# A change to a kernel

A Trainium2 kernel in raw Bass. Each change is traced through the code before it is run; then its result is given, and at the end why.

## The inputs

From the reference program:

~~~python
D_MODEL = 1024
BATCH = 1
SEQ = 256
DEPTH = 2
N_A_LAYERS = DEPTH // 2
N_B_LAYERS = DEPTH - N_A_LAYERS
N_DENSE = (DEPTH + 1) // 2
N_MOE = DEPTH // 2
RMS_EPS = 1e-6
A_HEADS = 4
A_INNER = D_MODEL
A_HEAD_DIM = A_INNER // A_HEADS
A_CONV = 4
A_CHUNK = 64
B_HEADS = 16
B_HEAD_DIM = D_MODEL // B_HEADS
B_KV_GROUPS = 4
B_REP = B_HEADS // B_KV_GROUPS
CMP_LEN = 32
CMP_STRIDE = 16
CMP_HIDDEN = 256
SEL_BLOCK = 64
SEL_TOPN = 16
WINDOW = 512
NSA_Q_BLOCK = 32
FORCED_SCORE = 1e4
FFN_DENSE = 2816
N_EXPERTS = 8
TOP_K = 2
FFN_EXPERT = 3584
FFN_TOKEN_BLOCK = 128
kernel_name = "yoco_mlstm_nsa_moe_block"
_drawn_inputs = setup_inputs
def setup_inputs(seed: int = 0) -> dict:
    key = jax.random.key(seed)
    ks = jax.random.split(key, 24)
    f32 = jnp.float32
    def nrm(k, shape, s):
        return jax.random.normal(k, shape, f32) * s
    D = D_MODEL
    HD = B_HEADS * B_HEAD_DIM
    GD = B_KV_GROUPS * B_HEAD_DIM
    i_bias = nrm(ks[4], (N_A_LAYERS, A_HEADS), 0.1)
    f_bias = jnp.linspace(3.0, 6.0, A_HEADS, dtype=f32)[None, :] + nrm(ks[5], (N_A_LAYERS, A_HEADS), 0.1)
    return {
        "x": nrm(ks[0], (BATCH, SEQ, D), 1.0),
        "norm_mix": 1.0 + nrm(ks[1], (DEPTH, D), 0.02),
        "norm_ffn": 1.0 + nrm(ks[2], (DEPTH, D), 0.02),
        "a_w_in": nrm(ks[3], (N_A_LAYERS, D, 4 * A_INNER + 2 * A_HEADS), D ** -0.5),
        "a_b_gate": jnp.concatenate([i_bias, f_bias], axis=-1),
        "a_conv": nrm(ks[6], (N_A_LAYERS, A_CONV, 2 * A_INNER), A_CONV ** -0.5),
        "a_norm_h": 1.0 + nrm(ks[7], (N_A_LAYERS, A_INNER), 0.02),
        "a_w_out": nrm(ks[8], (N_A_LAYERS, A_INNER, D), A_INNER ** -0.5),
        "norm_kv": 1.0 + nrm(ks[9], (D,), 0.02),
        "b_w_kv": nrm(ks[10], (D, 6 * GD), D ** -0.5),
        "b_cmp_pos": nrm(ks[11], (CMP_LEN, 2, B_HEAD_DIM), 0.02),
        "b_cmp_w1": nrm(ks[12], (2, CMP_LEN * B_HEAD_DIM, CMP_HIDDEN), (CMP_LEN * B_HEAD_DIM) ** -0.5),
        "b_cmp_w2": nrm(ks[13], (2, CMP_HIDDEN, B_HEAD_DIM), CMP_HIDDEN ** -0.5),
        "b_w_q": nrm(ks[14], (N_B_LAYERS, D, HD + 3 * B_HEADS), D ** -0.5),
        "b_b_gate": nrm(ks[15], (N_B_LAYERS, 3 * B_HEADS), 0.02),
        "b_w_out": nrm(ks[16], (N_B_LAYERS, HD, D), HD ** -0.5),
        "f_w_gu": nrm(ks[17], (N_DENSE, D, 2 * FFN_DENSE), D ** -0.5),
        "f_w_down": nrm(ks[18], (N_DENSE, FFN_DENSE, D), FFN_DENSE ** -0.5),
        "m_router": nrm(ks[19], (N_MOE, D, N_EXPERTS), D ** -0.5),
        "m_w_gu": nrm(ks[20], (N_MOE, N_EXPERTS, D, 2 * FFN_EXPERT), D ** -0.5),
        "m_w_down": nrm(ks[21], (N_MOE, N_EXPERTS, FFN_EXPERT, D), FFN_EXPERT ** -0.5),
        "norm_final": 1.0 + nrm(ks[22], (D,), 0.02),
    }
def setup_inputs(seed=0):
    import zlib
    import numpy as np
    out = dict(_drawn_inputs(seed))
    spreads = {}
    factors = {'norm_kv': 2.724, 'b_cmp_pos': 3.321, 'b_b_gate': 5.025, 'norm_final': 2.824}
    for name, (base, spread) in spreads.items():
        noise = np.random.default_rng([zlib.crc32(name.encode()), seed]).standard_normal(out[name].shape)
        drawn = base * np.exp(spread * noise) if base else spread * noise
        out[name] = __import__('jax').numpy.asarray(drawn.astype(out[name].dtype))
    for name, factor in factors.items():
        out[name] = (out[name] * factor).astype(out[name].dtype)
    return out
~~~

## The kernel

This version passes the check below. Parts that the changes do not touch are left out, as marked.

~~~python
import concourse.bass as bass
from concourse import mybir
from contextlib import ExitStack
P = 128
D, T = 1024, 256
NT, KD = T // P, D // P
HA, DA = 4, 256
HB, DB, G, R = 16, 64, 4, 4
NC_, CL, CS = 15, 32, 16
CH = 256
FD, NE, FE = 2816, 8, 3584
EPS = 1e-6
# ... lines 13 to 15 left out
SLOT = 2048
RAW, EXTRA, SPLIT = 8, 4, 4
# ... lines 18 to 23 left out
XW = 2 * 16 * G * NC_ + 12
XM = G * NC_ + 12
AHEAD = 3
MOE_AHEAD = 5
SC = 4
TURN = 4
C_GAIN = 0
C_CONV = C_GAIN + 56
# ... lines 32 to 37 left out
C_END = C_WS + KD * WS
def trunk(nc, x, packed, wts, moe, norm_ffn1, norm_final, out):
# ... lines 40 to 44 left out
    def sb(name, shape, dt=F32, at=None):
# ... lines 46 to 48 left out
        if at is None:
            at = edge[0]
# ... lines 51 to 53 left out
    w_hi, _ = sb("w_hi", [P, SPLIT, SLOT], FR)
    w_lo, _ = sb("w_lo", [P, RAW, SLOT], FR, raw_at)
    xs, _ = sb("xs", [P, NT, D])
    xn, xn_at = sb("xn", [P, NT, D])
    ht_hi, ht_at = sb("ht_hi", [P, KD, T], FR)
    ht_lo, _ = sb("ht_lo", [P, KD, T], FR)
# ... lines 60 to 62 left out
    pk, pk_at = sb("pk", [P, C_END])
# ... lines 64 to 67 left out
    ident, ident_at = sb("ident", [P, P])
# ... lines 69 to 82 left out
    kt, _ = sb("kt", [P, 2, G, T], F32, o); o += 2 * G * T * 4
    vv, _ = sb("vv", [P, NT, 2, G * DB], F32, o); o += NT * 2 * G * DB * 4
# ... lines 85 to 96 left out
    xc_hi, _ = sb("xc_hi", [P, XW], FR, ct_at)
    xc_lo, _ = sb("xc_lo", [P, XW], FR, sg_at)
    hid, _ = sb("hid", [G * NC_, 2, CH], F32, small_at)
# ... lines 100 to 117 left out
    hk_hi, hk_at = sb("hk_hi", [P, KD, T], FR)
    hk_lo, _ = sb("hk_lo", [P, KD, T], FR)
# ... lines 120 to 143 left out
    B = [ctx.enter_context(nc.psum_tensor(f"bank{i}", [P, 512], F32)) for i in range(8)]
    def sem(name):
        return ctx.enter_context(nc.semaphore(name))
    landed = [sem(f"landed{i}") for i in range(RING)]
    s_hi, s_lo, s_used, s_hh = sem("hi_ready"), sem("lo_ready"), sem("slot_used"), sem("half_hi_ready")
# ... lines 149 to 155 left out
    s_sq, s_rstd, s_xn = sem("squares_summed"), sem("rstd_ready"), sem("xn_ready")
    s_xt, s_hth, s_htl = sem("transposed"), sem("ht_hi_ready"), sem("ht_lo_ready")
# ... lines 158 to 163 left out
    s_qka, s_conv = sem("tap_applied"), sem("conv_done")
    s_v, s_vc, s_o, s_oc = sem("v_product"), sem("v_copied"), sem("o_product"), sem("o_gated")
    s_s, s_p, s_num, s_den, s_hs = sem("scores"), sem("weighted"), sem("numerator"), sem("inv_den"), sem("h_scaled")
# ... lines 167 to 173 stand in the diff
    s_qc = sem("q_copied")
    s_ng, s_ngb, s_nge = sem("nsa_gates"), sem("nsa_gates_biased"), sem("nsa_gates_exp")
    s_cs, s_cb, s_ce, s_cp = sem("cmp_scores"), sem("cmp_biased"), sem("cmp_exp"), sem("cmp_probs")
# ... lines 177 to 189 left out
    s_gab, s_grb, s_gtb, s_gb = sem("b_gathered"), sem("b_gathered_copied"), sem("b_gathered_transposed"), sem("b_rows_ready")
    s_bsilu, s_bact = sem("b_silu_done"), sem("b_act_done")
# ... lines 192 to 199 stand in the diff
        return moe[e, s // 2, :, :].rearrange("e p n -> p (e n)")
    def splits_before(n):
# ... lines 202 to 218 left out
            return hi_free(n + i * (2 * JOB_SLOTS))
        return i * (2 * JOB_SLOTS) + (hi_free(n + 4 * JOB_SLOTS) - 4 * JOB_SLOTS)
# ... lines 221 to 227 stand in the diff
            return place(n)
        r = max((n - N0 - UP_SLOTS) // ROUND, 0)
# ... lines 230 to 240 left out
        before = newest.get(b)
# ... lines 242 to 263 left out
    def slot_lo(n):
        b = buffer(n)
        return w_lo[:, b, :] if b < RAW else more_lo[(b - RAW) // 2][:, b % 2, :]
    def weights(buf, n, b):
        at = w_hi[:, hi_order(n) % SPLIT, :] if buf is w_hi else slot_raw(n) if buf is raw else slot_lo(n)
        return at.rearrange("p (a b) -> p a b", b=b)
# ... lines 270 to 273 left out
        return FIRST_T if i == 0 else 1 - FIRST_T
    def conv_bank(s, b):
# ... lines 276 to 281 stand in the diff
        else:
            engine.wait_ge(s_used, n + 1)
# ... lines 284 to 293 left out
    def _(sp):
        def load(n, src, i=0):
            if n >= RAW:
                sp.wait_ge(s_used, freed(i, n))
            sp.dma_start(slot_raw(n), src).then_inc(landed[lander(n)], 16)
        def load_pair(n, src, i=0):
            sp.wait_ge(s_used, freed(i, n + 1))
# ... lines 301 to 303 left out
        for n in range(N0):
            load(n, wts[n, :, :])
            if n == 0:
                sp.dma_start(pk[:], packed).then_inc(s_pk, 16)
# ... lines 308 to 314 left out
        def phase_loads(i, first, up, down):
            n = first
            for c in range(DOWN_SLOTS // 2):
# ... lines 318 to 321 left out
                if up is None and c == DOWN_SLOTS // 2 - 1:
                    load(n, job_slot(bass.ds(down, 1), UP_SLOTS + 2 * c), i)
                    sp.wait_ge(s_used, freed(i, n + 1))
                    sp.dma_start(slot_raw(n + 1), job_slot(bass.ds(down, 1), UP_SLOTS + 2 * c + 1)).then_inc(s_end, 16)
# ... lines 326 to 341 left out
        sp.wait_ge(s_used, rounds * (2 * JOB_SLOTS) + (N0 + UP_SLOTS + JOB_SLOTS))
        sp.dma_start(gfb[:], norm_final.partition_broadcast(P).rearrange("p a d -> p (a d)")).then_inc(s_gfb, 16)
        for n in range(4):
# ... lines 345 to 347 left out
            sp.dma_start(out[0, t * P:(t + 1) * P, w], xn[:, t, w]).then_inc(s_out, 16)
# ... lines 349 to 430 left out
    def _(act):
        a = nc.scalar.activation
        done = [0]
        def split_to(m):
            while done[0] <= min(m, N0 - 1 + TURN):
                n = done[0]
                act.wait_ge(landed[lander(n)], landing(0, n))
                if n >= SPLIT:
                    act.wait_ge(s_used, n - SPLIT + 1)
                a(w_hi[:, n % SPLIT, :], slot_raw(n), ACT.Copy).then_inc(s_hi, 1)
                done[0] += 1
# ... lines 442 to 449 left out
        def square(i, t, updates=None, dst=xn):
            if updates is not None:
                act.wait_ge(s_xu, updates + 2 * (t + 1))
            else:
                act.wait_ge(s_x[t], 16)
            a(dst[:, t, :], xs[:, t, :], ACT.Square, accum_out=stats[:, 4 * i + t:4 * i + t + 1]).then_inc(s_sq, 1)
        def squares(i, updates=None, dst=xn):
            for t in range(NT):
                square(i, t, updates, dst)
        def tile_high(t, gain, base, banks, pairs=range(4)):
            for b in pairs:
                act.wait_ge(s_xt, base + 4 * t + b + 1)
                for k in (2 * b, 2 * b + 1):
                    ins = a(ht_hi[:, k, t * P:(t + 1) * P], B[banks[b]][:, (k % 2) * P:(k % 2 + 1) * P], ACT.Copy,
                            scale=pk[:, C_GAIN + 8 * gain + k:C_GAIN + 8 * gain + k + 1])
                ins.then_inc(s_hth, 1)
        def ht_high(p, gain, base, dst=ht_hi, banks=(0, 1, 2, 3)):
            for b in range(4):
                act.wait_ge(s_xt, base + b + 1)
                if p == 4:
                    act.wait_ge(s_htl, 24 + 2 * b + 2)
                for k in (2 * b, 2 * b + 1):
                    a(dst[:, k, :], B[banks[b]][:, (k % 2) * 256:(k % 2) * 256 + 256], ACT.Copy,
                      scale=pk[:, C_GAIN + 8 * gain + k:C_GAIN + 8 * gain + k + 1]).then_inc(s_hth, 1)
# ... lines 474 to 477 left out
        a(ws_hi[:, :, 0:WS], pk[:, C_WS:C_END].rearrange("p (k n) -> p k n", k=KD), ACT.Copy).then_inc(s_wshi, 1)
        def softplus():
            act.wait_ge(s_lnx, 1)
            a(rows[:, 2, :], rows[:, 2, :], ACT.Exp, scale=-1.0).then_inc(s_ac, 1)
            act.wait_ge(s_ac, 1)
            a(rows[:, 2, :], rows[:, 2, :], ACT.Ln, bias=consts[0:4, 1:2]).then_inc(s_lnd, 1)
        def em_rows():
            act.wait_ge(s_rows, 1)
            a(rows[:, 7, :], rows[:, 6, :], ACT.Exp, scale=-1.0).then_inc(s_rows, 1)
            act.wait_ge(s_cols, 1)
            a(small[:, 16:32], B[5][:, 0:16], ACT.Copy).then_inc(s_colc, 1)
        for s in range(8):
            split_to(s + AHEAD)
            act.wait_ge(s_used, QK0 + s + 1)
            for b in (0, 1):
                blk = 2 * s + b
                a(qk[:, blk, :], conv_bank(s, b)[:, 0:T], ACT.Copy,
                  scale=pk[:, C_CONV + 4 * blk + 3:C_CONV + 4 * blk + 4]).then_inc(s_qka, 1)
# ... lines 496 to 505 left out
        for c in range(2):
            split_to(V0 + 2 * c + 1 + AHEAD)
            for t in range(NT):
                tile_ready(act, s_v, c, t, V0 + 2 * c + 1)
                a(va[:, t, 2 * c:2 * c + 2, 0:DA], B[2 + t - 2 * c][:, :].rearrange("p (h d) -> p h d", h=2),
                  ACT.Copy).then_inc(s_vc, 1)
# ... lines 512 to 515 left out
        def head_out(h):
            act.wait_ge(s_den, h + 1)
            for t in range(NT):
                a(xn[:, t, h * DA:(h + 1) * DA], num_banks(h)[t][:, 0:DA], ACT.Copy,
                  scale=stats[:, 52 + t:53 + t]).then_inc(s_hs, 1)
# ... lines 521 to 545 left out
        def act_high(bank, dst, n):
            act.wait_ge(s_tp, n)
            a(dst, bank, ACT.Copy).then_inc(s_tph, 1)
# ... lines 549 to 551 left out
        for c in range(6):
            n = FF0 + 4 * c
            width = 512 if c < 5 else 256
            split_to(n + (1 if c < 5 else 0) + AHEAD)
            for t in range(NT):
# ... lines 557 to 559 left out
                act.wait_ge(s_rstd, NT + t + 1)
                a(sg[:, t, 0:width], B[t][:, 0:width], ACT.Silu, scale=stats[:, 6 + t:7 + t]).then_inc(s_silu, 1)
            if c:
# ... lines 563 to 576 stand in the diff
                a(ct[64:128, i, 0::2, 0:T - 1], lower[:, :, 1:T], ACT.Copy).then_inc(s_kva, 1)
            else:
                a(kt[0:64, i - 2, 0::2, :], lower, ACT.Copy).then_inc(s_kva, 1)
                a(kt[64:128, i - 2, 0::2, :], lower, ACT.Copy).then_inc(s_kva, 1)
            if i == 2:
                act.wait_ge(s_xf, 2)
                act.wait_ge(s_const, 3)
                a(xc_hi[:], xf[:], ACT.Copy).then_inc(s_xch, 1)
        def q_copied(i):
            split_to(Q_SLOT[i] + AHEAD)
            act.wait_ge(s_used, Q_SLOT[i] + 1)
            a(qt[:, 2 * i:2 * i + 2, :], B[i % 2][:, :].rearrange("p (b t) -> p b t", b=2), ACT.Copy,
              scale=DB ** -0.5).then_inc(s_qc, 1)
        q_copied(0)
        q_copied(1)
# ... lines 592 to 598 stand in the diff
        act.wait_ge(s_hidt, 1)
        a(hidt[:].rearrange("p c h n -> p (c h n)"), B[4][:, 0:4 * G * NC_], ACT.Copy).then_inc(s_hidc, 1)
        act.wait_ge(s_ngb, 2)
        a(gat[:].rearrange("p t n -> p (t n)"), gat[:].rearrange("p t n -> p (t n)"), ACT.Exp, scale=-1.0).then_inc(s_nge, 1)
        q_copied(3)
        act.wait_ge(s_w2, 1)
        for odd in range(2):
            rows_ = slice(64 * odd, 64 * odd + 64)
            a(kc[rows_, :, 32 * odd:32 * odd + NC_], B[5][rows_, 0:G * NC_].rearrange("p (g n) -> p g n", g=G),
              ACT.Copy).then_inc(s_kc, 1)
        for r in range(R):
# ... lines 610 to 618 stand in the diff
        def cmp_t(t):
            act.wait_ge(s_ct, t + 1)
            a(pct[:, cmp_tile(t), :], B[7][:, :], ACT.Copy).then_inc(s_ctc, 1)
# ... lines 622 to 627 left out
        def head_t(n):
# ... lines 629 to 633 left out
            a(ptg[grp % 2][:, 0:blocks, n % R, :], B[(3, 6)[n % 2]][:, 0:blocks * P].rearrange("p (b q) -> p b q", b=blocks),
              ACT.Copy).then_inc(s_atc, 1)
        def group_high(grp):
            t, g = ORDER[grp]
            act.wait_ge(s_av, grp + 1)
            for odd in range(2):
                a(ht_hi[64 * odd:64 * odd + 64, 2 * g:2 * g + 2, t * P:(t + 1) * P],
                  B[4 + grp % 2][0:64, :].rearrange("p (k o q) -> p o k q", k=2, o=2)[:, odd, :, :],
                  ACT.Copy).then_inc(s_aoh, 1)
        head_exp(0)
        for n in range(2 * HB):
            first = sc[:, n % SC, 0:P * (head(n)[0] + 1)]
            act.wait_ge(s_cf, n + 1)
            a(first, first, ACT.Copy, scale=coef[:, 0, n:n + 1]).then_inc(s_sca, 1)
# ... lines 648 to 651 left out
            if n:
                head_t(n - 1)
            if n in (4, 12):
# ... lines 655 to 662 stand in the diff
        group_high(2 * G - 2)
        split_to(BO0 + 3)
        group_high(2 * G - 1)
# ... lines 666 to 678 stand in the diff
        act.wait_ge(s_le, 1)
        a(rt[:, 2, :], rt[:, 1, :], ACT.Exp).then_inc(s_lex, 1)
        split_to(N0 + 2)
        split_to(N0 - 1 + TURN)
        def gathered_rows(h, bank, a_job):
            act.wait_ge(s_ga, a_job * 2 + (h + 1))
            a(rows_g[:, h * 512:(h + 1) * 512], bank[:, :], ACT.Copy).then_inc(s_gr, 1)
        def gathered_high(h, bank, a_job):
            act.wait_ge(s_gt, a_job * 2 + (h + 1))
            a(ht_hi[:, 2 * h:2 * h + 2, :].rearrange("p k (o t) -> p (k o) t", o=2),
              bank[:, :].rearrange("p (k t) -> p k t", k=4), ACT.Copy).then_inc(s_gah, 1)
        def rows_b_copied(bank, b_job):
            act.wait_ge(s_gab, b_job + 1)
            a(rows_b[:], bank[:, :], ACT.Copy).then_inc(s_grb, 1)
        def gathered_b(bank, b_job):
            act.wait_ge(s_gtb, b_job + 1)
            a(xb[:].rearrange("p (o k) t -> p o k t", o=2), bank[:, :].rearrange("p (k o t) -> p o k t", k=4, o=2),
              ACT.Copy).then_inc(s_gb, 1)
        def places_copied(job, k):
            act.wait_ge(s_gs, job + 1)
            a(gcol[:, k:k + 1], B[6][:, 2 * P:2 * P + 1], ACT.Copy).then_inc(s_gc, 1)
            a(selt[:, k, :], B[6][:, 0:2 * P], ACT.Copy).then_inc(s_sgc, 1)
# ... lines 701 to 705 left out
        def phase(i, first, up, up_plus, down, gather, gather_job):
# ... lines 707 to 709 left out
            def split(m):
                while nxt[0] <= min(m, length - 1 + (TURN if gather is not None else 0)):
                    n = first + nxt[0]
                    if is_split(n):
                        act.wait_ge(landed[lander(n)], landing(i, n))
                        act.wait_ge(s_used, hi_freed(i, n))
                        a(w_hi[:, hi_order(n) % SPLIT, :], slot_raw(n), ACT.Copy).then_inc(s_hi, 1)
                    nxt[0] += 1
            def used(m):
                act.wait_ge(s_used, i * (2 * JOB_SLOTS) + (first + m + 1))
            def high_a(c, plus):
                act.wait_ge(s_tp, (i + plus) * 7 + (11 + c + 1))
                a(at_hi[:, 4 * c * P:(4 * c + 4) * P], B[4 + c % 2][:, :], ACT.Copy).then_inc(s_tph, 1)
            def silu_b(c):
                if c >= 2:
                    act.wait_ge(s_bact, i * 7 + (c - 1))
                a(sgb[:, c % 2, :], B[0][:, 0:256], ACT.Silu).then_inc(s_bsilu, 1)
            def turned_b(c):
                act.wait_ge(s_bt, i * 7 + (c + 1))
                src = B[4 + c % 2][:, 0:256].rearrange("p (b o t) -> p o b t", b=2, o=2)
                a(at_b[:, 4 * c:4 * c + 4, :].rearrange("p (o b) t -> p o b t", o=2), src, ACT.Copy).then_inc(s_bat, 1)
            for m in range(DOWN_SLOTS):
# ... lines 732 to 736 left out
                last = up_slot(c, h, 1, paired)
                split(min(last + MOE_AHEAD, length + 1) if paired else last + AHEAD)
                if up == 0 and h == 0:
                    used(last)
                    act.wait_ge(s_mul, (i + up_plus) * 7 + (12 + c))
                    a(sg[:, 0, :], B[0][:, :], ACT.Silu).then_inc(s_silu, 1)
# ... lines 743 to 765 left out
            if down is not None:
                act.wait_ge(s_gc, i * 2 + (down + 1))
# ... lines 768 to 798 left out
    def _(dve):
        v = nc.vector
        done, ch = [0], [0]
        def split_to(m):
            while done[0] <= min(m, N0 - 1 + TURN):
                n = done[0]
                dve.wait_ge(s_hi, n + 1)
                v.tensor_tensor(slot_lo(n), slot_raw(n), w_hi[:, n % SPLIT, :].bitcast(F32),
                                ALU.subtract).then_inc(s_lo, 1)
                done[0] += 1
# ... lines 809 to 819 left out
        def normed_tile(i, t):
            dve.wait_ge(s_rstd, NT * i + t + 1)
            v.tensor_scalar(xn[:, t, :], xs[:, t, :], stats[:, 4 * i + 2 + t:4 * i + 3 + t], None,
                            ALU.mult).then_inc(s_xn, 1)
        def normed(i):
            for t in range(NT):
                normed_tile(i, t)
        def tile_low(p, t, gain, banks, pairs=range(4)):
# ... lines 828 to 835 left out
        def ht_low(p, gain, hi=ht_hi, lo=ht_lo, banks=(0, 1, 2, 3), pairs=range(4)):
            for b in pairs:
                dve.wait_ge(s_hth, 8 * p + 2 * b + 2)
                for k in (2 * b, 2 * b + 1):
                    v.scalar_tensor_tensor(lo[:, k, :], B[banks[b]][:, (k % 2) * 256:(k % 2) * 256 + 256],
                                           pk[:, C_GAIN + 8 * gain + k:C_GAIN + 8 * gain + k + 1],
                                           hi[:, k, :].bitcast(F32), ALU.mult, ALU.subtract).then_inc(s_htl, 1)
        def residual(stage, banks, last_slot, parts=range(4)):
            for n in parts:
                b = banks[n]
                t, half = divmod(n, 2)
                if n < 3:
                    dve.wait_ge(s_y, 3 * stage + n + 1)
                else:
                    dve.wait_ge(s_used, last_slot + 1)
                xv = xs[:, t, half * 512:(half + 1) * 512]
                v.tensor_tensor(xv, xv, B[b][:, :], ALU.add).then_inc(s_xu, 1)
        normed(0)
        dve.wait_ge(s_hi, 1)
        first = slice(0, SLOT // 2), slice(SLOT // 2, SLOT)
        v.tensor_tensor(slot_lo(0)[:, first[0]], slot_raw(0)[:, first[0]], w_hi[:, 0, first[0]].bitcast(F32), ALU.subtract).then_inc(s_half0, 1)
        ht_low(0, 0, pairs=(0, 1))
        v.tensor_tensor(slot_lo(0)[:, first[1]], slot_raw(0)[:, first[1]], w_hi[:, 0, first[1]].bitcast(F32), ALU.subtract).then_inc(s_lo, 1)
        done[0] += 1
        ht_low(0, 0, pairs=(2, 3))
# ... lines 861 to 897 left out
        v.tensor_tensor(ws_hi[:, :, WS:WS + NE], small_weights[:, :, 64:64 + NE], ws_hi[:, :, 64:64 + NE].bitcast(F32),
                        ALU.subtract).then_inc(s_wslo, 1)
# ... lines 900 to 906 left out
        def weighted(h):
# ... lines 908 to 911 left out
            v.scalar_tensor_tensor(pd[:, h % 2, :], B[4 + h % 2][:, 0:384], DA ** -0.5, wd[:, h, :],
                                   ALU.mult, ALU.mult).then_inc(s_p, 1)
# ... lines 914 to 930 left out
        for b in range(2):
            dve.wait_ge(s_hr, b + 1)
            for t in range(NT):
                dve.wait_ge(s_oc, 2 * b + t + 1)
                for h in (2 * b, 2 * b + 1):
# ... lines 936 to 939 left out
                    if h == 3:
                        dve.wait_ge(s_dc, ch[0])
                        ins.then_inc(s_xn, 1)
# ... lines 943 to 955 left out
        def dense_low(c):
            for b in range(2 if c < 5 else 1):
                dve.wait_ge(s_tph, 2 * c + b + 1)
                dst = slice((4 * c + 2 * b) * T, (4 * c + 2 * b + 2) * T)
                v.tensor_tensor(at_lo[:, dst], B[4 + b][:, :], at_hi[:, dst].bitcast(F32), ALU.subtract).then_inc(s_tpl, 1)
        for c in range(6):
            n = FF0 + 4 * c
            width = 512 if c < 5 else 256
            split_to(n + (1 if c < 5 else 0) + AHEAD)
            if c:
                dense_low(c - 1)
            split_to(n + (3 if c < 5 else 1) + AHEAD)
            for t in range(NT):
                tile_ready(dve, s_u, c, t, n + (3 if c < 5 else 1))
                dve.wait_ge(s_silu, 2 * c + t + 1)
                if c:
                    dve.wait_ge(s_tp, 2 * c)
# ... lines 973 to 983 stand in the diff
                dve.wait_ge(s_kvd, 2 * c + 2)
                dst = xf[:, 960 * c:960 * c + 960].rearrange("p (j n) -> p j n", j=16)
                for g in range(G):
                    src = ct[:, c, g, :]
                    blocks = bass.AP(src.tensor, src.offset, [list(src.ap[0]), [2, 16], [CS, NC_]])
                    pos = pk[:, C_POS + 16 * c:C_POS + 16 * c + 16].rearrange("p (j o) -> p j o", o=1).broadcast_to([P, 16, NC_])
                    ins = v.tensor_tensor(dst[:, :, g * NC_:(g + 1) * NC_], blocks, pos, ALU.add)
                    if g == G - 1:
# ... lines 992 to 994 left out
                        ins.then_inc(s_dc, 1)
                        ch[0] += 1
# ... lines 997 to 1003 stand in the diff
            else:
                v.tensor_copy(kt[0:64, i - 2, 1::2, :], upper).then_inc(s_kvd, 1)
                v.tensor_copy(kt[64:128, i - 2, 1::2, :], upper).then_inc(s_kvd, 1)
# ... lines 1007 to 1009 left out
        v.tensor_tensor(xc_lo[:], xf[:], xc_hi[:].bitcast(F32), ALU.subtract).then_inc(s_xf, 1)
        split_to(Q_SLOT[2] + AHEAD)
        dve.wait_ge(s_ng, 1)
        for n, col in enumerate((8, 36)):
            v.tensor_tensor(gat[:, :, 24 * n:24 * n + 24],
                            B[2][:, T:T + 2 * WS].rearrange("p (t n) -> p t n", t=2)[:, :, col:col + 24],
                            pk[:, C_BG + 24 * n:C_BG + 24 * n + 24].rearrange("p (o n) -> p o n", o=1)
# ... lines 1017 to 1022 left out
        def cmp_bias(t):
# ... lines 1024 to 1029 left out
            v.tensor_tensor(p, p, cmx[:, 0, :].rearrange("p (h o) -> p h o", o=1).broadcast_to([P, HB, NC_]),
                            ALU.subtract).then_inc(s_cb, 1)
# ... lines 1032 to 1037 left out
        def cmp_probs(t):
# ... lines 1039 to 1043 left out
            v.tensor_tensor(p, p, cmx[:, 1, :].rearrange("p (h o) -> p h o", o=1).broadcast_to([P, HB, NC_]),
                            ALU.mult).then_inc(s_cp, 1)
# ... lines 1046 to 1057 left out
        def head_scale(n):
# ... lines 1059 to 1062 left out
            v.tensor_tensor(coef[:, :, n:n + 1], coef[:, :, n:n + 1],
                            gat[:, t, 3 * h + 1:3 * h + 3].rearrange("p (b o) -> p b o", o=1), ALU.mult).then_inc(s_cf, 1)
            dve.wait_ge(s_cf, n + 1)
            last = sc[:, n % SC, lk:2 * lk]
            v.tensor_scalar(last, last, coef[:, 1, n:n + 1], None, ALU.mult).then_inc(s_scd, 1)
        def group_low(grp):
            t, g = ORDER[grp]
            dve.wait_ge(s_aoh, 2 * grp + 2)
            for odd in range(2):
                dst = (slice(64 * odd, 64 * odd + 64), slice(2 * g, 2 * g + 2), slice(t * P, (t + 1) * P))
                v.tensor_tensor(ht_lo[dst], B[4 + grp % 2][0:64, :].rearrange("p (k o q) -> p o k q", k=2, o=2)[:, odd, :, :],
                                ht_hi[dst].bitcast(F32), ALU.subtract).then_inc(s_aol, 1)
# ... lines 1075 to 1233 left out
        def phase(i, first, up, up_plus, down, gather, gather_job):
# ... lines 1235 to 1260 left out
            for m in range(DOWN_SLOTS):
# ... lines 1262 to 1264 left out
                last = up_slot(c, h, 1, paired)
# ... lines 1266 to 1316 left out
        for t in range(NT):
            inv = stats[:, 18 + t:19 + t]
            dve.wait_ge(s_rstd, 4 * NT + t + 1)
            for half in range(2):
                w = slice(half * 512, half * 512 + 512)
                v.scalar_tensor_tensor(xn[:, t, w], xs[:, t, w], inv, gfb[:, w], ALU.mult, ALU.mult).then_inc(s_fin, 1)
    @block.tensor
    def _(pe):
        mm = nc.tensor.matmul
        def mm3(out_, sh, sl, mh, ml, first, last):
            mm(out_, sh, mh, start=first, stop=False)
            mm(out_, sh, ml, start=False, stop=False)
            return mm(out_, sl, mh, start=False, stop=last)
        def wait_slot(n, i=None):
            pe.wait_ge(s_lo, (n if i is None else i * JOB_SLOTS + n) + 1)
        def transposed(p, xn_count, banks=(0, 1, 2, 3)):
            for t in range(NT):
                pe.wait_ge(s_xn, xn_count - NT + t + 1)
                for k in range(KD):
                    ins = nc.tensor.transpose(B[banks[k // 2]][:, (k % 2) * 256 + t * P:(k % 2) * 256 + (t + 1) * P],
                                              xn[:, t, k * P:(k + 1) * P], ident[:])
                    if t == NT - 1 and k % 2:
                        ins.then_inc(s_xt, 1)
        def turned_tile(t, xn_count, banks):
            pe.wait_ge(s_xn, xn_count)
            for k in range(KD):
                ins = nc.tensor.transpose(B[banks[k // 2]][:, (k % 2) * P:(k % 2 + 1) * P], xn[:, t, k * P:(k + 1) * P], ident[:])
                if k % 2:
                    ins.then_inc(s_xt, 1)
        def turned_x(t, stage, halves, banks):
            for h in halves:
                pe.wait_ge(s_xu, 4 * stage + 2 * t + h + 1)
                for k in range(4 * h, 4 * h + 4):
                    ins = nc.tensor.transpose(B[banks[k // 2]][:, (k % 2) * P:(k % 2 + 1) * P], xs[:, t, k * P:(k + 1) * P],
                                              ident[:])
                    if k % 2:
                        ins.then_inc(s_xt, 1)
        def fresh_tile(p, t, k):
            pe.wait_ge(s_htl, 8 * p + 4 * t + k // 2 + 1)
        def fresh_k(fresh, k, n=1):
            if fresh is not None:
                pe.wait_ge(s_htl, 8 * fresh + k + n)
        def hth(k, t):
            return ht_hi[:, k, t * P:(t + 1) * P]
        def htl(k, t):
            return ht_lo[:, k, t * P:(t + 1) * P]
        def features(n, bank, fresh=None, hi=ht_hi, lo=ht_lo):
            wait_slot(n)
            for b in range(2):
                for k in range(KD):
                    if b == 0:
                        fresh_k(fresh, k)
                    ins = mm3(bank[:, b * 256:b * 256 + 256], weights(w_hi, n, 256)[:, k, b * P:(b + 1) * P],
                              weights(w_lo, n, 256)[:, k, b * P:(b + 1) * P], hi[:, k, :], lo[:, k, :],
                              k == 0, k == KD - 1)
            ins.then_inc(s_used, 1)
        def wide(n, b, banks, kt0, nkt, first, last, sem_, hi=hth, lo=htl, fresh=None):
# ... lines 1374 to 1382 left out
            ins.then_inc(s_used, 1)
        def down(n, banks, kt0, first, last, hi=hth, lo=htl, fresh=None):
            wait_slot(n)
            fresh_k(fresh, kt0, 2)
            for t in range(NT):
                for half in range(2):
                    for k in range(2):
                        w = slice(half * 512, half * 512 + 512)
                        ins = mm3(B[banks[2 * t + half]][:, :], hi(kt0 + k, t), lo(kt0 + k, t),
                                  weights(w_hi, n, 1024)[:, k, w], weights(w_lo, n, 1024)[:, k, w],
                                  first and k == 0, last and k == 1)
# ... lines 1394 to 1400 stand in the diff
                        if t == 0 and half == 0:
                            wait_slot(n + s)
                        if fresh is not None and half == 0:
                            fresh_tile(fresh, t, kt0 + 2 * s)
# ... lines 1405 to 1411 stand in the diff
                            ins.then_inc(s_used, 1)
                        elif last and s == 1:
                            ins.then_inc(s_y, 1)
                        if (t, half, s) in turns:
                            turns[(t, half, s)]()
        def small_features(bank, fresh=None):
            for k in range(KD):
                fresh_k(fresh, k)
                ins = mm3(bank[0:WS, 0:T], ws_hi[:, k, 0:WS], ws_lo[:, k, :], ht_hi[:, k, :], ht_lo[:, k, :],
                          k == 0, k == KD - 1)
            return ins
        def small_tokens(bank, src):
# ... lines 1424 to 1437 left out
        ins.then_inc(s_used, 1)
# ... lines 1439 to 1459 left out
        def scores(h):
# ... lines 1461 to 1465 left out
            bank = B[4 + h % 2]
# ... lines 1467 to 1501 left out
        def first_gates():
            for t in range(NT):
                for half in range(2):
                    wait_slot(FF0 + half)
                    for k in range(4):
                        kt = 4 * half + k
# ... lines 1508 to 1510 left out
                    if t == 1:
                        ins.then_inc(s_used, 1)
# ... lines 1513 to 1516 left out
        def dense_t(c):
            pe.wait_ge(s_mul, 2 * c + 2)
            for b in range(2 if c < 5 else 1):
                if c:
                    pe.wait_ge(s_tpl, 2 * (c - 1) + b + 1)
# ... lines 1522 to 1546 left out
        dense_t(5)
        def ath(k, t):
            return at_hi[:, k * T + t * P:k * T + (t + 1) * P]
# ... lines 1550 to 1565 stand in the diff
            if c == 0:
                pe.wait_ge(s_xf, 3)
            for half in range(2):
                n = W10 + 2 * c + half
                wait_slot(n)
# ... lines 1571 to 1577 stand in the diff
        pe.wait_ge(s_qc, 1)
        features(Q_SLOT[2], B[0])
        pe.wait_ge(s_sfc, 1)
        small_tokens(B[2], sc[0:WS, 2, 0:T]).then_inc(s_ng, 1)
        pe.wait_ge(s_hid, 2)
        pe.wait_ge(s_kva, 8)
        pe.wait_ge(s_kvd, 8)
        for c in range(2):
            for hb in range(2):
                ins = nc.tensor.transpose(B[4][:, (2 * c + hb) * 60:(2 * c + hb) * 60 + 60],
                                          hid[:, c, hb * P:(hb + 1) * P], ident[0:G * NC_, 0:G * NC_])
        ins.then_inc(s_hidt, 1)
        pe.wait_ge(s_qc, 2)
        features(Q_SLOT[3], B[1])
        pe.wait_ge(s_hidc, 1)
        w2 = pk[:, C_W2:C_W2 + 256].rearrange("p (c h d) -> p c h d", c=2, h=2)
        for top in (0, 64):
            for hb in range(2):
                mm(B[5][top:top + 64, 0:G * NC_], w2[:, 0, hb, :], hidt[:, 0, hb, :], start=hb == 0, stop=hb == 1)
        for g in range(G):
            for hb in range(2):
                ins = mm(B[6][0:NC_, g * DB:(g + 1) * DB], hidt[:, 1, hb, g * NC_:(g + 1) * NC_], w2[:, 1, hb, :],
# ... lines 1600 to 1613 stand in the diff
                         kc[:, 2 * pair // R, :], start=True, stop=True)
            if pairs[-1] == HB // 2 - 1:
                ins.then_inc(s_cs, 1)
        def cmp_transpose(t):
            pe.wait_ge(s_cp, t + 1)
            for g in range(G):
                ins = nc.tensor.transpose(B[7][:, g * P:(g + 1) * P],
                                          pc[:, g * R:(g + 1) * R, :].rearrange("p h n -> p (h n)"), ident[:])
            ins.then_inc(s_ct, 1)
        def head_scores(n):
            t, h = head(n)
            lk = P * (t + 1)
            lo = 64 * (h % 2)
# ... lines 1627 to 1630 left out
        def head_transpose(n):
# ... lines 1632 to 1636 left out
            for b in range(blocks):
                ins = nc.tensor.transpose(B[(3, 6)[n % 2]][:, b * P:(b + 1) * P], sc[:, n % SC, b * P:(b + 1) * P], ident[:])
            ins.then_inc(s_at, 1)
        def group_part(grp, j):
            t, g = ORDER[grp]
# ... lines 1642 to 1648 stand in the diff
            if j < 2 * (t + 1):
                b, k = divmod(j, t + 1)
                mm(bank[0:64, :], vv[:, k, b, g * DB:(g + 1) * DB], ptg[grp % 2][:, j, :, :]
                   .rearrange("p r q -> p (r q)"), start=j == 0, stop=False)
            ins = mm(bank[0:64, j * P:(j + 1) * P], vbd[:, g, j * DB:(j + 1) * DB], pct[:, t, g * P:(g + 1) * P],
                     start=False, stop=j == R - 1)
            if j == R - 1:
                ins.then_inc(s_av, 1)
        pe.wait_ge(s_qc, 4)
        pe.wait_ge(s_ngb, 2)
# ... lines 1659 to 1666 stand in the diff
            if n > R:
                group_part((n - 1) // R - 1, (n - 1) % R)
            if n == 5:
                pe.wait_ge(s_ctc, 1)
# ... lines 1671 to 1678 stand in the diff
        def heads_ready(k):
            pe.wait_ge(s_aol, 2 * (1 + max(ORDER.index((t, k)) for t in range(NT))))
        for k in range(2):
            heads_ready(k)
            down(BO0 + k, (0, 1, 2, 7), 2 * k, k == 0, False)
            if k == 0:
                for j in range(R):
                    group_part(2 * G - 1, j)
# ... lines 1687 to 1689 left out
        down_two(BO0 + 2, (0, 1, 2, 7), 4, False, True,
# ... lines 1691 to 1711 left out
        def gather(h, bank, job, first=False):
# ... lines 1713 to 1748 left out
        def gu(i, n, s, bank, kind):
# ... lines 1750 to 1764 left out
            ins.then_inc(s_used, 1)
        def down_part(i, n, d, kind, to=2):
            if kind == 0:
                wait_split(i, n)
                pe.wait_ge(s_tpl, i * 7 + (11 + d // 2 + 1))
# ... lines 1770 to 1796 left out
        def phase(i, first, up, up_plus, down, gather_at, gather_job, following):
# ... lines 1798 to 1887 left out
            if paired:
                pe.wait_ge(s_sgc, i * 2 + (down + 2))
# ... lines 1890 to 1914 left out
def kernel(**inputs):
# ... lines 1916 to 1939 left out
    w_in, w_o, w_kv = kp(f["a_w_in"][0]), kp(f["a_w_out"][0]), kp(f["b_w_kv"])
# ... lines 1941 to 1949 left out
    parts = [w_in[:, :, c * 256:(c + 1) * 256] for c in range(8)]
    for c in range(4):
# ... lines 1952 to 1964 stand in the diff
        wts[n].reshape(part.shape)[...] = part
    moe = np.empty((NE, JOB_SLOTS // 2, P, 2 * SLOT), np.float32)
# ... lines 1967 to 1978 left out
~~~

## The check

Each version is built for the chip and then run in the instruction-level simulator with its race detector on. The run must end, and the outputs must be finite and agree with the reference within bounds. A version can fail by a data race, a semaphore race, a deadlock, NaN or inf, wrong values, a read of memory that it has not written, or a refusal by the build. The simulator fills memory that was never written with NaN and refuses most reads of bytes that still belong to an earlier tile.

## Change 1, to the kernel above

~~~diff
--- before.py
+++ after.py
@@ -167,7 +167,7 @@
     s_hq, s_hr = sem("h_squares"), sem("h_rstd")
     s_g, s_silu, s_u, s_mul = sem("gate_half"), sem("silu_done"), sem("up_half"), sem("act_done")
     s_tp, s_tph, s_tpl = sem("act_transposed"), sem("at_hi_ready"), sem("at_lo_ready")
-    s_kva, s_kvd = sem("kv_copied_act"), sem("kv_copied_dve")
+    s_kva, s_kvd, s_vvc = sem("kv_copied_act"), sem("kv_copied_dve"), sem("values_copied")
     s_xf, s_xch = sem("blocks_ready"), sem("blocks_hi")
     s_hid, s_hidt, s_hidc = sem("hidden_ready"), sem("hidden_transposed"), sem("hidden_t_copied")
     s_w2, s_kc = sem("compressed"), sem("compressed_copied")
@@ -192,8 +192,10 @@
     s_bt, s_bat = sem("b_act_transposed"), sem("b_at_ready")
     s_yh, s_yl, s_yb, s_scat, s_fin = sem("y_hi_ready"), sem("y_lo_ready"), sem("b_y_ready"), sem("scattered"), sem("final_ready")
     QK0, V0, O0, WO0 = 0, 8, 12, 16
-    FF0, DN0, KV0, W10, VV0, BO0, N0 = 20, 42, 53, 59, 65, 67, 71
-    Q_SLOT = (57, 58, 63, 64)
+    FF0, DN0, VV0, KV0, W10, BO0, N0 = 20, 42, 53, 55, 61, 67, 71
+    Q_SLOT = (59, 60, 65, 66)
+    TURNED = ([(3, 0, b) for b in range(4)] + [(4, 0, 0), (4, 0, 1)] + [(3, 1, b) for b in range(4)]
+              + [(4, 0, 2), (4, 0, 3)] + [(4, 1, b) for b in range(4)])
     def job_slot(e, s):
         return moe[e, s // 2, :, (s % 2) * SLOT:(s % 2) * SLOT + SLOT].rearrange("e p n -> p (e n)")
     def job_pair(e, s):
@@ -221,7 +223,7 @@
     def place(n):
         return (n + 1) % RAW
     TURNS = [place(n) for n in range(N0 - RAW, N0 - 4)] + [RAW, RAW + 1] + [place(n) for n in range(N0 - 4, N0)] + [RAW + 2, RAW + 3]
-    EXTRA_FREE = (VV0 + 2, VV0 + 2, N0, N0 + 1)
+    EXTRA_FREE = (KV0 + 4, KV0 + 4, N0, N0 + 1)
     ROUND = 2 * JOB_SLOTS
     def buffer(n):
         if n < N0:
@@ -276,6 +278,14 @@
         return B[s % 3][:, b * 256:b * 256 + 256] if s else B[6 + b][:, 0:256]
     def num_banks(h):
         return (B[4], B[5]) if h == HA - 1 else (B[6], B[7])
+    def turned_at(t, k):
+        if t == 0:
+            return B[4 + k // 2][:, (k % 2) * P:(k % 2 + 1) * P]
+        return B[2 + k // 4][:, (k % 4) * P:(k % 4 + 1) * P]
+    def turned_count(p, t, b):
+        return 24 + TURNED.index((p, t, b)) + 1
+    def shared(t, b):
+        return b if t == 0 else b | 1
     def tile_ready(engine, sem_, c, t, n):
         if t == 0:
             engine.wait_ge(sem_, c + 1)
@@ -563,14 +573,33 @@
                 dense_high(c - 1)
             split_to(n + (3 if c < 5 else 1) + AHEAD)
         dense_high(5)
-        split_to(KV0 - 1 + AHEAD)
-        squares(2, 4)
-        ht_high(3, 3, 20, hk_hi)
-        ht_high(4, 4, 20)
+        split_to(VV0 + 1)
+        def stream_high(p, t, pairs):
+            for b in pairs:
+                if p == 3:
+                    act.wait_ge(s_xt, 20 + 4 * t + shared(t, b) + 1)
+                else:
+                    act.wait_ge(s_htl, turned_count(3, t, shared(t, b)))
+                for k in (2 * b, 2 * b + 1):
+                    ins = a((hk_hi if p == 3 else ht_hi)[:, k, t * P:(t + 1) * P], turned_at(t, k), ACT.Copy,
+                            scale=pk[:, C_GAIN + 8 * p + k:C_GAIN + 8 * p + k + 1])
+                ins.then_inc(s_hth, 1)
+        square(2, 0, 4)
+        stream_high(3, 0, range(4))
+        stream_high(4, 0, (0, 1))
+        square(2, 1, 4)
+        split_to(KV0)
+        stream_high(3, 1, range(4))
+        stream_high(4, 0, (2, 3))
+        stream_high(4, 1, range(4))
+        split_to(KV0 + 1)
+        for t in range(NT):
+            act.wait_ge(s_used, VV0 + 2)
+            a(vv[:, t, :, :], B[t][:, :].rearrange("p (b d) -> p b d", b=2), ACT.Copy).then_inc(s_vvc, 1)
         for i in range(4):
             split_to(KV0 + i + AHEAD)
             act.wait_ge(s_used, KV0 + i + 1)
-            bank = B[4 + i % 2]
+            bank = B[6 + i % 2]
             lower = bank[0:64, :].rearrange("p (b t) -> p b t", b=2)
             if i < 2:
                 a(ct[0:64, i, 0::2, :], lower, ACT.Copy).then_inc(s_kva, 1)
@@ -592,7 +621,7 @@
         for c in range(2):
             split_to(W10 + 2 * c + 1 + AHEAD)
             act.wait_ge(s_used, W10 + 2 * c + 2)
-            a(hid[:, c, :], B[6 + c][0:G * NC_, 0:CH], ACT.Silu).then_inc(s_hid, 1)
+            a(hid[:, c, :], B[4 + c][0:G * NC_, 0:CH], ACT.Silu).then_inc(s_hid, 1)
         act.wait_ge(s_sf, 1)
         a(sc[0:WS, 2, 0:T], B[2][0:WS, 0:T], ACT.Copy).then_inc(s_sfc, 1)
         q_copied(2)
@@ -610,9 +639,6 @@
             a(vbd[32 * r:32 * r + NC_, :, r * DB:(r + 1) * DB],
               B[6][0:NC_, 0:G * DB].rearrange("p (g d) -> p g d", g=G), ACT.Copy).then_inc(s_kc, 1)
         split_to(BO0 + 1)
-        def v_copied(i):
-            act.wait_ge(s_used, VV0 + i + 1)
-            a(vv[:, :, i, :], B[4 + i][:, :].rearrange("p (t d) -> p t d", t=2), ACT.Copy).then_inc(s_kva, 2)
         def cmp_exp(t):
             act.wait_ge(s_cb, t + 1)
             a(pc[:, :, 0:NC_], pc[:, :, 0:NC_], ACT.Exp).then_inc(s_ce, 1)
@@ -655,8 +681,6 @@
                 cmp_t(n // 12)
             if n > 2 * R and n % R == 1:
                 group_high(n // R - 2)
-            if n in (2, 3):
-                v_copied(n - 2)
             if n in (24, 26):
                 split_half(BO0 + 2, n == 26)
         head_t(2 * HB - 1)
@@ -666,13 +690,13 @@
         act.dma_start(g1b[:], norm_ffn1.partition_broadcast(P).rearrange("p a d -> p (a d)")).then_inc(s_g1b, 16)
         split_to(N0 + 1)
         square(3, 0, 8)
-        tile_high(0, 6, 24, (0, 3, 6, 1))
-        tile_high(1, 6, 24, (4, 5, 2, 7), (0, 1))
+        tile_high(0, 6, 28, (0, 3, 6, 1))
+        tile_high(1, 6, 28, (4, 5, 2, 7), (0, 1))
         act.wait_ge(s_xu, 11)
         a(xn[:, 1, 0:512], xs[:, 1, 0:512], ACT.Square, accum_out=stats[:, 20:21]).then_inc(s_sqh, 1)
         act.wait_ge(s_xu, 12)
         a(xn[:, 1, 512:D], xs[:, 1, 512:D], ACT.Square, accum_out=stats[:, 13:14]).then_inc(s_sq, 1)
-        tile_high(1, 6, 24, (4, 5, 2, 7), (2, 3))
+        tile_high(1, 6, 28, (4, 5, 2, 7), (2, 3))
         for t in range(NT):
             act.wait_ge(s_lgt, t + 1)
             a(lgt[0:2 * NE, t, :], B[3 * t][0:2 * NE, 0:P], ACT.Copy).then_inc(s_lgc, 1)
@@ -973,11 +997,28 @@
                 v.scalar_tensor_tensor(av[:, t, 0:width], B[2 + t][:, 0:width], stats[:, 6 + t:7 + t], sg[:, t, 0:width],
                                        ALU.mult, ALU.mult).then_inc(s_mul, 1)
         dense_low(5)
-        split_to(KV0 - 2 + AHEAD)
-        residual(1, (0, 1, 2, 3), KV0 - 1)
-        normed(2)
-        ht_low(3, 3, hk_hi, hk_lo)
-        ht_low(4, 4)
+        split_to(VV0 + 1)
+        def stream_low(p, t, pairs):
+            hi, lo = (hk_hi, hk_lo) if p == 3 else (ht_hi, ht_lo)
+            for b in pairs:
+                dve.wait_ge(s_hth, turned_count(p, t, shared(t, b)))
+                for k in (2 * b, 2 * b + 1):
+                    ins = v.scalar_tensor_tensor(lo[:, k, t * P:(t + 1) * P], turned_at(t, k),
+                                                 pk[:, C_GAIN + 8 * p + k:C_GAIN + 8 * p + k + 1],
+                                                 hi[:, k, t * P:(t + 1) * P].bitcast(F32), ALU.mult, ALU.subtract)
+                ins.then_inc(s_htl, 1)
+        residual(1, (0, 1, 2, 3), VV0 - 1, (0, 1))
+        normed_tile(2, 0)
+        stream_low(3, 0, (0, 1))
+        residual(1, (0, 1, 2, 3), VV0 - 1, (2, 3))
+        stream_low(3, 0, (2, 3))
+        normed_tile(2, 1)
+        stream_low(4, 0, (0, 1))
+        stream_low(3, 1, range(4))
+        split_to(KV0)
+        stream_low(4, 0, (2, 3))
+        stream_low(4, 1, range(4))
+        split_to(KV0 + 1)
         def token_blocks():
             for c in range(2):
                 dve.wait_ge(s_kva, 2 * c + 2)
@@ -997,7 +1038,7 @@
         for i in range(4):
             split_to(KV0 + i + AHEAD)
             dve.wait_ge(s_used, KV0 + i + 1)
-            upper = B[4 + i % 2][64:128, :].rearrange("p (b t) -> p b t", b=2)
+            upper = B[6 + i % 2][64:128, :].rearrange("p (b t) -> p b t", b=2)
             if i < 2:
                 v.tensor_copy(ct[0:64, i, 1::2, :], upper).then_inc(s_kvd, 1)
                 v.tensor_copy(ct[64:128, i, 1::2, 0:T - 1], upper[:, :, 1:T]).then_inc(s_kvd, 1)
@@ -1394,7 +1435,7 @@
                     if last and 2 * t + half < 3:
                         ins.then_inc(s_y, 1)
             ins.then_inc(s_used, 1)
-        def down_two(n, banks, kt0, first, last, turns, fresh=None):
+        def down_two(n, banks, kt0, first, last, turns, fresh=None, hi=hth, lo=htl):
             for t in range(NT):
                 for half in range(2):
                     for s in range(2):
@@ -1405,7 +1446,7 @@
                         w = slice(half * 512, half * 512 + 512)
                         for k in range(2):
                             kt = kt0 + 2 * s + k
-                            ins = mm3(B[banks[2 * t + half]][:, :], hth(kt, t), htl(kt, t),
+                            ins = mm3(B[banks[2 * t + half]][:, :], hi(kt, t), lo(kt, t),
                                       weights(w_hi, n + s, 1024)[:, k, w], weights(w_lo, n + s, 1024)[:, k, w],
                                       first and s == 0 and k == 0, last and s == 1 and k == 1)
                         if t == 1 and half == 1:
@@ -1550,16 +1591,40 @@
         def atl(k, t):
             return at_lo[:, k * T + t * P:k * T + (t + 1) * P]
         pe.wait_ge(s_silu, 12)
-        for k in range(11):
-            pe.wait_ge(s_tpl, min(k + 1, 11))
-            down(DN0 + k, (0, 1, 2, 3), 2 * k, k == 0, k == 10, ath, atl)
-        transposed(3, 6)
+        for k in range(9):
+            pe.wait_ge(s_tpl, k + 1)
+            down(DN0 + k, (0, 1, 2, 3), 2 * k, k == 0, False, ath, atl)
+        pe.wait_ge(s_tpl, 11)
+        def stream_turned(t):
+            pe.wait_ge(s_xn, 5 + t)
+            for k in range(KD):
+                ins = nc.tensor.transpose(turned_at(t, k), xn[:, t, k * P:(k + 1) * P], ident[:])
+                if k % 2:
+                    ins.then_inc(s_xt, 1)
+        def values(i, t):
+            n = VV0 + i
+            wait_slot(n)
+            for k in range(KD):
+                if i == 0:
+                    pe.wait_ge(s_htl, turned_count(3, t, k // 2))
+                ins = mm3(B[t][:, i * 256:(i + 1) * 256], hk_hi[:, k, t * P:(t + 1) * P], hk_lo[:, k, t * P:(t + 1) * P],
+                          weights(w_hi, n, 256)[:, k, :], weights(w_lo, n, 256)[:, k, :], k == 0, k == KD - 1)
+            if t == NT - 1:
+                ins.then_inc(s_used, 1)
+        down_two(DN0 + 9, (0, 1, 2, 3), 18, False, True, {(1, 1, 0): lambda: stream_turned(0)}, None, ath, atl)
+        values(0, 0)
+        stream_turned(1)
+        values(1, 0)
+        values(0, 1)
+        values(1, 1)
+        pe.wait_ge(s_htl, turned_count(4, 0, 3))
         for i in range(4):
             if i >= 2:
                 pe.wait_ge(s_kva, 2 * (i - 1))
                 pe.wait_ge(s_kvd, 2 * (i - 1))
-            features(KV0 + i, B[4 + i % 2], None if i else 3, hk_hi, hk_lo)
-        pe.wait_ge(s_htl, 40)
+            features(KV0 + i, B[6 + i % 2], None, hk_hi, hk_lo)
+        pe.wait_ge(s_htl, turned_count(4, 1, 3))
+        pe.wait_ge(s_vvc, 2)
         for i in range(2):
             features(Q_SLOT[i], B[i])
         for c in range(2):
@@ -1571,7 +1636,7 @@
                 for j in range(8):
                     jj = 8 * half + j
                     at = 960 * c + 60 * jj
-                    ins = mm3(B[6 + c][0:XM, 0:CH], xc_hi[:, at:at + XM], xc_lo[:, at:at + XM],
+                    ins = mm3(B[4 + c][0:XM, 0:CH], xc_hi[:, at:at + XM], xc_lo[:, at:at + XM],
                               weights(w_hi, n, CH)[:, j, :], weights(w_lo, n, CH)[:, j, :], jj == 0, jj == 15)
                 ins.then_inc(s_used, 1)
         small_features(B[2]).then_inc(s_sf, 1)
@@ -1600,14 +1665,6 @@
                          start=hb == 0, stop=hb == 1)
         ins.then_inc(s_w2, 1)
         pe.wait_ge(s_kc, 6)
-        def values(i, t):
-            n = VV0 + i
-            wait_slot(n)
-            for k in range(KD):
-                ins = mm3(B[4 + i][:, t * 256:(t + 1) * 256], hk_hi[:, k, t * P:(t + 1) * P], hk_lo[:, k, t * P:(t + 1) * P],
-                          weights(w_hi, n, 256)[:, k, :], weights(w_lo, n, 256)[:, k, :], k == 0, k == KD - 1)
-            if t == NT - 1:
-                ins.then_inc(s_used, 1)
         def cmp_scores(t, pairs):
             for pair in pairs:
                 ins = mm(B[7][:, pair * 64:pair * 64 + 48], qt[:, pair, cmp_tile(t) * P:(cmp_tile(t) + 1) * P],
@@ -1642,7 +1699,8 @@
             if j == 0:
                 pe.wait_ge(s_atc, R * (grp + 1))
                 pe.wait_ge(s_ctc, 1 if t == FIRST_T else 2)
-                pe.wait_ge(s_kva, 12)
+                pe.wait_ge(s_kva, 8)
+                pe.wait_ge(s_vvc, 2)
                 if grp >= 2:
                     pe.wait_ge(s_aol, 2 * (grp - 1))
             bank = B[4 + grp % 2]
@@ -1659,8 +1717,6 @@
         for n in range(3):
             head_scores(n)
         cmp_scores(0, range(HB // 2))
-        for t in range(NT):
-            values(0, t)
         for n in range(2 * HB):
             if n + 3 < 2 * HB:
                 head_scores(n + 3)
@@ -1671,8 +1727,6 @@
             if n in (5, 6):
                 cmp_scores(1, range(4 * (n - 5), 4 * (n - 5) + 4))
             head_transpose(n)
-            if n < 2:
-                values(1, n)
             if n in (3, 11):
                 cmp_transpose(n // 11)
         group_part(2 * G - 2, R - 1)
@@ -1952,13 +2006,12 @@
         parts += [w_in[:, k:k + 4, 2 * D + c * 512:2 * D + (c + 1) * 512] for k in (0, 4)]
     parts += [w_o[:, 2 * k:2 * k + 2, :] for k in range(4)]
     parts += gated(w_gu, w_dn, FD)
-    parts += [w_kv[:, :, b * 256:(b + 1) * 256] for b in (0, 1, 2, 4)]
+    parts += [w_kv[:, :, b * 256:(b + 1) * 256] for b in (3, 5, 0, 1, 2, 4)]
     parts += [w_q[:, :, c * 256:(c + 1) * 256] for c in (0, 1)]
     for c in range(2):
         w1 = kp(f["b_cmp_w1"][c])
         parts += [w1[:, j:j + 8, :] for j in (0, 8)]
     parts += [w_q[:, :, c * 256:(c + 1) * 256] for c in (2, 3)]
-    parts += [w_kv[:, :, b * 256:(b + 1) * 256] for b in (3, 5)]
     parts += [w_bo[:, 2 * k:2 * k + 2, :] for k in range(4)]
     wts = np.empty((len(parts), P, SLOT), np.float32)
     for n, part in enumerate(parts):
~~~

### Trace

1. The hunks in order.
 - Semaphores: `s_vvc` is added.
 - Slots: VV0 65→53, KV0 53→55, W10 59→61, BO0 67 and N0 71 unchanged, Q_SLOT (59,60,65,66). The list `TURNED` has 16 entries.
 - `EXTRA_FREE`: VV0+2 (old 67) becomes KV0+4 = 59.
 - Helpers `turned_at`, `turned_count`, `shared`.
 - ScalarE: per-tile squares, `stream_high`, the `vv` copy from B[0], B[1]; kv banks 4/5→6/7; `hid` banks 6/7→4/5; `v_copied` removed; `tile_high` base 24→28.
 - VectorE: `stream_low`, split residual.
 - TensorE: nine `down` plus `down_two`, `stream_turned`, `values` moved; `group_part` waits; late `values` removed.
 - Host: `parts` order.

2. Slot map. Host order after dense (FF0 20..41, DN0 42..52): kv blocks 3,5 at 53,54; blocks 0,1,2,4 at 55..58; q0,q1 at 59,60; w1 at 61..64; q2,q3 at 65,66; w_bo at 67..70. These match VV0, KV0, Q_SLOT, W10, BO0. TensorE consumes in the order 53,54,55..58,59,60,61..64,65,66,67. `s_used` is therefore incremented in slot order, provided the two `values` increments come in order: (0,0),(1,0),(0,1) inc,(1,1) inc. DN0+9 and DN0+10 are 51 and 52, ahead of them.

3. `down_two` slot increments. Its printed lines say `if t == 1 and half == 1:` then `ins.then_inc(s_used, 1)`, for s=0 then s=1, giving 52 then 53. `elif last and s == 1` increments `s_y` for (0,0),(0,1),(1,0): three, matching residual's `3 * stage + n + 1`. Residual n=3 waits `s_used >= VV0-1+1 = 53`, the total after slot 52. It closes.

4. Where is `stream_turned(0)` placed? After (t=1, half=0, s=1)? The key is (1,1,0), run after that product and after its `s_used` increment, before (1,1,1). It waits `s_xn >= 5`. The prior count is 4 (old `transposed(3, 6)` waited 6-2+t+1 = 5+t). The VectorE chain for that is residual parts 0,1, waiting `s_y` 4 and 5, and normed_tile(2,0), needing `s_rstd`. Those `s_y` increments come at (0,0,1) and (0,1,1), earlier. ACT `square(2, 0, 4)` waits `s_xu >= 4+2 = 6`: stage 0 gives 4 and parts 0,1 give 2. No cycle arises. The transposes write B[4..7], two 128-column blocks per bank. TensorE has waited `s_tpl >= 11`, and dense_low(5) (2·5+1 = 11) is the last; it reads B[4], and the other banks' reads are earlier on VectorE. B[6] and B[7]: what used them last is left out, but the dense transposes use B[4+b], and B[6]/B[7] held earlier head numerators, whose consumers ran ahead of the dense stage. The `at_hi` copies by ACT are ordered since `at_lo` subtraction waits on them.

5. `s_xt` counts: base 20. Stream tile 0 gives 21..24, tile 1 gives 25..28. Old phase 3 gave 4 increments (20..24), hence base 24→28 in `tile_high`. Those `tile_high` waits are `28+4*t+b+1`. It matches. The old phases 3 and 4 gave `s_hth` 8 per phase; the new: per pair one increment, tiles 2 × pairs 4 × phases 2 = 16 against the old 16. Later totals hold at 40. `s_htl` likewise 16, from 24 to 40.

6. `TURNED` order against issue order.
 - ACT issues (3,0,0..3), (4,0,0),(4,0,1), (3,1,0..3), (4,0,2),(4,0,3), (4,1,0..3). This equals TURNED.
 - VectorE issues (3,0,0),(3,0,1),(3,0,2),(3,0,3),(4,0,0),(4,0,1),(3,1,*),(4,0,2),(4,0,3),(4,1,*). Also equal. Indexes: 25..28, 29,30, 31..34, 35,36, 37..40.

7. Bank conflicts during streaming. Tile 0: pair b is bank 4+b exclusively. ACT (3,0,b) waits `20+b+1`; TensorE goes on to bank 4+b+1. VectorE (3,0,b) waits `s_hth` 24+b+1, so ACT has left the bank. ACT (4,0,b) waits `s_htl` turned_count(3,0,b), so VectorE has left it; VectorE (4,0,b) waits ACT. Tile 1: pairs 0,1 share B[2], pairs 2,3 B[3]. ACT (3,1,b) waits `20+4+(b|1)+1` = 26 or 28, so TensorE has finished the bank. VectorE (3,1,0) waits turned_count(3,1,1) = 32, meaning ACT finished both pairs. ACT (4,1,0) waits `s_htl` 32, VectorE having finished both; VectorE (4,1,0) waits turned_count(4,1,1). This closes.

8. Does `stream_turned(1)` overwrite B[2], B[3] while residual reads them? It waits `s_xn >= 6`, from normed_tile(2,1), issued after residual parts 2,3 on VectorE and dependent through `s_xu`→ACT square(2,1,4), which waits `s_xu >= 8`→`s_rstd`. So both reads completed. Does `values(0,0)`, which writes B[0], follow residual part 0? It waits `s_htl` 25, after VectorE's (3,0,0), which transitively follows `s_xu` 6. B[1] for (0,1) likewise, via `s_htl` 31 and part 1.

9. Accumulation. `values(0,t)` starts in columns 0:256 of B[t] with start; `values(1,t)` starts columns 256:512 of the same bank. The Trainium skill's PSUM page says `first_mm` clears bits over the bank, data kept, so a finished group is unharmed. Groups in B[0]: (0,0) ends before (1,0) begins. `values(1,·)` carries no `s_htl` wait, but (1,0) follows (0,0), whose waits reached 28, and (1,1) follows (0,1) reaching 34. The transposes similarly interleave in other banks.

10. Deadlock over weight splits. TensorE values(0,0) needs `s_lo` 54 and values(1,0) needs slot 54. ACT `split_to(VV0 + 1)` comes before the stream: splitting 54 needs `s_used >= 54-4+1 = 51`, from slot 50, `down` number 8. Slot 53 needs 50. No block on 51 or 52. VectorE `split_to(VV0+1)` then proceeds. Do `slot_lo` and raw loads allow it? Raw depth is 8, so loading 54 needs an older slot used. ACT then `split_to(KV0)` = 55 needs used 52, met after slot 51 at (1,1,0); this sits before stream_high(3,1), which TensorE needs; slot 51's increment precedes stream_turned(0). `split_to(KV0+1)` = 56 needs 53, slot 52 done. Fine. Next `split_to(KV0+0+3)` = 58 needs `s_used >= 55`: slots 53 and 54 done. It comes after the vv copy, which waits VV0+2 = 55. VectorE `split_to(KV0)` merely needs `s_hi` 56, which ACT gives before (3,1). TensorE slot 55 needs `s_lo` 56: issued before VectorE (4,0,2). Good.

11. Kv features write B[6], B[7]. TensorE waits turned_count(4,0,3) = 36, so VectorE has read B[7] last for (4,0,3) and ACT before it. B[4], B[5] were freed at 30. hk is complete at 34. Then the features loop: i=2 waits `s_kva >= 2`, `s_kvd >= 2`; ACT and VectorE read different halves of one bank, partitions 0:64 against 64:128, different quadrants. i=3 waits 4.

12. Q features in B[0], B[1] wait `s_htl` 40 and `s_vvc` 2. W1 products write B[4+c]; earlier users were turned tiles. Then hidt transposes write B[4]: `pe.wait_ge(s_hid, 2)` covers the B[4], B[5] SiLU reads. B[5] w2 likewise. B[6] for w2 values: TensorE waits `s_kva` 8 and `s_kvd` 8 earlier. XM rows 72 in B[4+c][0:XM]: do rows 60..72 leave has_written anything? Later writers start afresh. `cmp_scores` writes B[7], last read by kv i=3, under those same waits. Small_features B[2]: its last reader was (4,1,1), below 40.

13. `vv` write: `vv[:, t, :, :]` is [P,2,256] from B[t] split "(b d)", b=2; block 3 in columns 0:256, block 5 in 256:512. The old code placed i at `vv[:, :, i, :]`, the same. Is `vv`'s memory, in a chained region with `kt` at `o`, aliased to something still live earlier now? The base of `o` is omitted. `kt` is written at i=2,3 shortly after, in the same region, while `vv` follows it. If it overlaid the dense `at_hi`/`at_lo`/`sg`/`av`, those end with slot 52, and `s_used` 55 covers the reads. An overlay with `ct`, `xf` or `xc` would be live now; `xc_hi` sits at `ct_at` and `xc_lo` at `sg_at`, named separately. An overlay with `xn` is covered only for tile transposes done, which `s_used` 55 also implies. The omitted lines decide any further overlap.

14. Semaphore totals. `s_kva` was 8 from kv plus 4 from v_copied; now 8, and `group_part` waits 8 with `s_vvc` 2. Other `s_kva` waits, `2 * (i - 1)`, `2*c+2` and 8, stand. The loop's removed v_copied took B[4], B[5], which groups use; group banks 4+grp%2 now have as earlier readers hidc (B[4]) and kc (B[5]), and TensorE waits `s_kc` 6 and `s_hidc` 1.

15. `EXTRA_FREE` 59: the extra buffers 0,1 are freed when `s_used` reaches 59, after slot 58. Previously it waited 67, after the last `values` read of hk. Those extra buffers presumably lie on hk (`hk_at` returned): hk is now last read by `features(KV0+3)`, slot 58. The count 59 fits; ACT and VectorE writes to hk precede that.

16. Weighing. The schedule, counts and banks all tally. The riskiest new access is the earlier `vv` write in its overlaid region, guarded by `act.wait_ge(s_used, VV0 + 2)`. The remaining risk lies in omitted layout lines. The forecast is a pass.

Verdict before the run: it passes the check (chance of passing: 77 in 100).

### Result

The version failed with a data race.

~~~text
RaceCondition: Single-core race (core 0)
READ(w_hi_50) without proper synchronization with prior op WRITE(w_hi_50) which is Activation instruction #375, but this READ is only synchronized with Activation instructions through #373.
Prior Instruction I-2526 : ACT Activation out=[dt.float32r@w_hi_50_set+3072:[[8192, 128], [1, 1024]]] in=[dt.float32@raw_49_set+13312:[[16384, 128], [1, 1024]], 0, 1, 0] func=ActivationFunctionType.Copy  update:S[hi_ready]++1
Current Instruction I-4731 : DVE TensorTensor wait:S[hi_ready]>=70 out=[dt.float32r@w_lo_51_set+13312:[[16384, 128], [1, 1024]]] in=[dt.float32@raw_49_set+13312:[[16384, 128], [1, 1024]], dt.float32@w_hi_50_set+3072:[[8192, 128], [1, 1024]]] op=AluOpType.subtract  update:S[lo_ready]++1
~~~

## Trying a fix

The prior write is ScalarE's #375, the reader VectorE's I-4731. In `w_hi`, offset 3072 is index 1 plus 1024, and the raw offset 13312 is place 6 plus 1024: the second half of slot 69, `BO0 + 2`. That slot belongs to `split_half(BO0 + 2, n == 26)`, and VectorE's wait for `hi_ready` 70 means its completion. The change raised `Q_SLOT[3]` from 64 to 66, so `q_copied(3)` now calls `split_to(69)` instead of `split_to(67)`. Slot 69 is split whole and `s_hi` reaches 70 early; `split_half` then rewrites it, and 70 does not cover #375. A repair must stop whole splits at `BO0 + 1`. Capping `q_copied` keeps the new slot order and the two halves. VectorE's printed `split_to(Q_SLOT[2] + AHEAD)` ends at 68 and needs no cap.

~~~diff
--- before.py
+++ after.py
@@ -613,5 +613,5 @@
                 a(xc_hi[:], xf[:], ACT.Copy).then_inc(s_xch, 1)
         def q_copied(i):
-            split_to(Q_SLOT[i] + AHEAD)
+            split_to(min(Q_SLOT[i] + AHEAD, BO0 + 1))
             act.wait_ge(s_used, Q_SLOT[i] + 1)
             a(qt[:, 2 * i:2 * i + 2, :], B[i % 2][:, :].rearrange("p (b t) -> p b t", b=2), ACT.Copy,
~~~

Slots 0 to 68 give `s_hi` 69, so the second half of slot 69 becomes the increment to 70 and slot 70 follows through `split_to(BO0 + 3)`. Slot 68 is already split by `q_copied(2)`, so no wait moves earlier. The risk is a left-out VectorE split that reaches 69 before its halves: it would now deadlock. Faults after this point may also have been hidden. A pass is more likely than not. Chance of passing: 77 in 100.

The patched version passed the check.

The run confirms that capping `q_copied` removes the race and that no left-out VectorE split deadlocks; the patched version was not run on a chip. The patch cures the fault and gives up only `q_copied(3)`'s unintended reach into slot 69. "A repair must stop whole splits at `BO0 + 1`" is too strong: `split_to(BO0 + 3)` still splits slot 70 whole, and splitting slot 69 whole on both engines, without halves, could be another repair, which was not run.

## Why change 1 failed

The message puts the read after ScalarE's instructions through #373 only, and the write is #375. A wait for a count orders one engine's read after another engine's write only if that count cannot be reached before the write completes; otherwise another wait must order them. Before the change, the reach of `q_copied(3)` ended at 67, two slots short of the one split by halves, so the count stood for the second half.

On a chip the reported pair likely copies the same raw bytes again. The extra `s_hi` increment likely leaves slot 70 unsplit or signalled early, which could give wrong values. `split_half`'s body is not printed and this is not run, so harm is unclear.

The trace in hindsight. Step 2 checked `Q_SLOT` only against the host order of `parts` and the order in which TensorE uses the slots. Step 10 traced the splits as far as `split_to(KV0+0+3)` = 58 and stopped. No step visited `split_to(Q_SLOT[i] + AHEAD)` with the new values. The unchecked assumption was that look-ahead splits tied to moved slots still end before the slots that are split specially.

The printed code was enough to test it: after `q_copied(3)` comes `split_to(BO0 + 1)`, which the failing version had already passed, and then `split_half(BO0 + 2, n == 26)`.

Step 16's claim that the "counts and banks all tally" therefore covered more than was counted: `s_hi` was followed only to slot 58. Its sentence "The remaining risk lies in omitted layout lines" is false, since the fault lay in the printed `split_to(Q_SLOT[i] + AHEAD)`. Step 16 named the earlier `vv` write as the riskiest access, and step 15 rested on "presumably" for the place of the extra buffers. The patched version passed with both left as they were.

To carry over. When slots are renumbered but a look-ahead constant is kept, recompute the reach of every `split_to(slot + AHEAD)` and check that none now covers a slot that later code splits another way, because the earlier split then already brings the semaphore to the count that a later wait takes for the second one.
